# A change to a kernel

A Trainium2 kernel in raw Bass. Each change is traced through the code before it is run; then its result is given, and at the end why.

## The inputs

From the reference program:

~~~python
D_MODEL = 1024
BATCH = 1
SEQ = 256
DEPTH = 2
MIX_WIDTH = D_MODEL
ATTN_HEADS = 8
HEAD_DIM = 64
ATTN_WIDTH = ATTN_HEADS * HEAD_DIM
DILATED_PATTERNS = ((128, 1), (512, 4), (2048, 16))
QUERY_BLOCK = 128
ROPE_THETA = 500000.0
ROPE_DIM = HEAD_DIM // 4
POOL_WINDOWS = (2, 4, 8, 16)
POOL_GROUPS = len(POOL_WINDOWS)
POOL_WIDTH = MIX_WIDTH - ATTN_WIDTH
POOL_GROUP_DIM = POOL_WIDTH // POOL_GROUPS
AB_IN_WIDTH = 3 * ATTN_WIDTH + POOL_WIDTH
SGU_CHUNK = 128
SGU_GROUPS = 8
SGU_WIDTH = MIX_WIDTH
SGU_GROUP_DIM = SGU_WIDTH // SGU_GROUPS
PEER_HEADS = 8
PEER_N_KEYS = 128
PEER_EXPERTS = PEER_N_KEYS * PEER_N_KEYS
PEER_TOPK = 16
PEER_QUERY_DIM = 256
PEER_HALF_DIM = PEER_QUERY_DIM // 2
PEER_TOKEN_BLOCK = 512
N_EVEN = (DEPTH + 1) // 2
N_ODD = DEPTH // 2
RMS_EPS = 1e-6
NEG_INF = -1e30
kernel_name = "hybrid_dilated_pool_sgu_peer_encoder"
_drawn_inputs = setup_inputs
def setup_inputs(seed: int = 0) -> dict:
    key = jax.random.key(seed)
    ks = jax.random.split(key, 20)
    f32 = jnp.float32
    def nrm(k, shape, scale):
        return jax.random.normal(k, shape, f32) * scale
    return {
        "x": nrm(ks[0], (BATCH, SEQ, D_MODEL), 1.0),
        "norm_mix": 1.0 + nrm(ks[1], (DEPTH, D_MODEL), 0.02),
        "norm_ffn": 1.0 + nrm(ks[2], (DEPTH, D_MODEL), 0.02),
        "norm_final": 1.0 + nrm(ks[3], (D_MODEL,), 0.02),
        "ab_w_in": nrm(ks[4], (N_EVEN, D_MODEL, AB_IN_WIDTH), D_MODEL ** -0.5),
        "ab_w_out": nrm(ks[5], (N_EVEN, MIX_WIDTH, D_MODEL), MIX_WIDTH ** -0.5),
        "pool_w": nrm(ks[6], (N_EVEN, POOL_GROUPS, POOL_GROUP_DIM, POOL_GROUP_DIM), POOL_GROUP_DIM ** -0.5),
        "pool_scale": 1.0 + nrm(ks[7], (N_EVEN, POOL_WIDTH), 0.02),
        "c_w_in": nrm(ks[8], (N_ODD, D_MODEL, 2 * SGU_WIDTH), D_MODEL ** -0.5),
        "c_norm": 1.0 + nrm(ks[9], (N_ODD, SGU_WIDTH), 0.02),
        "c_w_s": nrm(ks[10], (N_ODD, SGU_GROUPS, SGU_CHUNK, SGU_CHUNK), SGU_CHUNK ** -0.5),
        "c_b_s": 1.0 + nrm(ks[11], (N_ODD, SGU_GROUPS, SGU_CHUNK), 0.02),
        "c_w_out": nrm(ks[12], (N_ODD, SGU_WIDTH, D_MODEL), SGU_WIDTH ** -0.5),
        "peer_w_q": nrm(ks[13], (DEPTH, D_MODEL, PEER_HEADS * PEER_QUERY_DIM), D_MODEL ** -0.5),
        "peer_sub_keys": nrm(ks[14], (DEPTH, PEER_HEADS, 2, PEER_N_KEYS, PEER_HALF_DIM), PEER_HALF_DIM ** -0.5),
        "peer_w_down": nrm(ks[15], (DEPTH, PEER_EXPERTS, D_MODEL), D_MODEL ** -0.5),
        "peer_w_up": nrm(ks[16], (DEPTH, PEER_EXPERTS, D_MODEL), PEER_HEADS ** -0.5),
    }
def setup_inputs(seed=0):
    import zlib
    import numpy as np
    out = dict(_drawn_inputs(seed))
    spreads = {}
    factors = {}
    for name, (base, spread) in spreads.items():
        noise = np.random.default_rng([zlib.crc32(name.encode()), seed]).standard_normal(out[name].shape)
        drawn = base * np.exp(spread * noise) if base else spread * noise
        out[name] = __import__('jax').numpy.asarray(drawn.astype(out[name].dtype))
    for name, factor in factors.items():
        out[name] = (out[name] * factor).astype(out[name].dtype)
    return out
~~~

## The kernel

This version passes the check below. Parts that the changes do not touch are left out, as marked.

~~~python
from contextlib import ExitStack
import numpy as np
import concourse.bass as bass
from concourse import mybir
F32 = mybir.dt.float32
F32R = mybir.dt.float32r
I32 = mybir.dt.int32
U32 = mybir.dt.uint32
ALU = mybir.AluOpType
ACT = mybir.ActivationFunctionType
AX = mybir.AxisListType
P = 128
LAYERS = 2
SEQ = 256
TILES = SEQ // P
DM = 1024
DC = DM // P
PROJ = 2048
# ... lines 19 to 21 left out
QUARTERS = 4
HEADS = 8
HD = 64
ROT = HD // 8
WINDOWS = (2, 4, 8, 16)
PATTERNS = ((128, 1), (512, 4), (2048, 16))
GROUPS = 8
RH = 8
HALVES = 2 * RH
KEYS = 128
# ... lines 32 to 35 left out
BLOCKS = KEYS
RAW = 4
WHI = 4
WLO = 2
GHS = 4
TOK = 4
TGROUPS = SEQ // TOK
IN_BLOCKS, OUT_BLOCKS, Q_BLOCKS = 16, 8, 16
MIX_BLOCKS = IN_BLOCKS + OUT_BLOCKS + Q_BLOCKS
Q_FROM = IN_BLOCKS + OUT_BLOCKS
UP_FROM = MIX_BLOCKS + BLOCKS
LAYER = UP_FROM + BLOCKS
# ... lines 48 to 54 stand in the diff
CN_AT = 3072
BS_AT = 4096
POOLM_AT = 4608
POOLED_AT = 6656
# ... lines 59 to 62 left out
PROJ_AT = 16384
QKT_AT = 20480
VN_AT = 20480
PR_AT = 22528
PT_AT = 26624
HN_AT = 30720
# ... lines 69 to 79 left out
def build_trunk(nc, x_d, gam_d, gfin_d, tab_d, ident_d, iota_d, iotac_d, lncount_d, poolm_d, poolw_d,
                pscale_d, wm_d, ws_d, bs_d, cnorm_d, subk_d, wd_d, wu_d, out_d):
    ctx = ExitStack()
    with ctx:
        def sb(name, shape, dt):
            return ctx.enter_context(nc.sbuf_tensor(name, shape, dt))
        def sem(name):
            return ctx.enter_context(nc.semaphore(name))
        arena = sb("arena", [P, BLOCKS * SEQ], F32)
        xs = sb("xs", [P, TILES, DM], F32)
# ... lines 90 to 96 left out
        ident = sb("ident", [P, P], F32)
        iota = sb("iota", [P, P], F32)
        iotac = sb("iotac", [P, CAND], F32)
        gam = sb("gam", [P, 2 * LAYERS, DC], F32)
        tab = sb("tab", [P, 2, TILES, ROT], F32)
        pscale = sb("pscale", [P, len(WINDOWS)], F32)
# ... lines 103 to 112 left out
        ps = ctx.enter_context(nc.psum_tensor("ps", [P, 8, 512], F32))
# ... lines 114 to 123 left out
        proj = at(PROJ_AT, TILES, PROJ)
        u_sb = at(PROJ_AT, TILES, DM)
        v_sb = at(PROJ_AT + TILES * DM, TILES, DM)
        vn = at(VN_AT, TILES, DM)
        qkT = at(QKT_AT, DC, SEQ)
        probs = at(PR_AT, HEADS, TILES * SEQ)
        probsT = at(PT_AT, HEADS, TILES * SEQ)
        poolm = at(POOLM_AT, TILES, len(WINDOWS), SEQ)
        pooledT = at(POOLED_AT, len(WINDOWS), SEQ)
        ws = at(WS_AT, GROUPS, P)
        cnorm = at(CN_AT, DM)
        bs = at(BS_AT, GROUPS)
        hn = at(HN_AT, TILES, DM)
# ... lines 137 to 155 left out
        hh = hT_hi[:, :].rearrange("p (c t) -> p c t", t=SEQ)
        hl = hT_lo[:, :].rearrange("p (c t) -> p c t", t=SEQ)
# ... lines 158 to 162 left out
        x_loaded = [sem(f"x_loaded{k}") for k in range(2)]
        consts_loaded, tabs_loaded = sem("consts_loaded"), sem("tabs_loaded")
        subk_loaded = sem("subk_loaded")
        sgu_loaded, gfin_loaded = sem("sgu_loaded"), sem("gfin_loaded")
        raw_full = [sem(f"raw_full{s}") for s in range(RAW)]
        out_stored = sem("out_stored")
        sumsq_done, total_done, std_done, rinv_done = (
            sem("sumsq_done"), sem("total_done"), sem("std_done"), sem("rinv_done"))
        hn_done, hT_psum = sem("hn_done"), sem("hT_psum")
        hh_done, hl_done = sem("hh_done"), sem("hl_done")
        x_ready, prime_done = sem("x_ready"), sem("prime_done")
        proj_sb = sem("proj_sb")
        pool_psum, pooled_sb, poolmix_psum = sem("pool_psum"), sem("pooled_sb"), sem("poolmix_psum")
        rot_done, qkT_psum, qkT_sb = sem("rot_done"), sem("qkT_psum"), sem("qkT_sb")
        s_psum, nmax_done, exp_done, p_done = sem("s_psum"), sem("nmax_done"), sem("exp_done"), sem("p_done")
        pT_psum, pT_sb, pv_psum = sem("pT_psum"), sem("pT_sb"), sem("pv_psum")
        vn_done, sgu_psum, gated_done = sem("vn_done"), sem("sgu_psum"), sem("gated_done")
        gT_psum = sem("gT_psum")
        qT_sb, sc_psum, sc_sb = sem("qT_sb"), sem("sc_psum"), sem("sc_sb")
        best_done, gexp_done, idg_done, idg_psum = (
# ... lines 183 to 188 stand in the diff
        iota3 = iota[:, :].unsqueeze(1).to_broadcast([P, TOK, P])
        def blocks(eng, body, first, last):
            with eng.Fori(first // RAW, last // RAW) as i:
                for j in range(RAW):
                    body(i * RAW + j, j)
        block = ctx.enter_context(nc.Block())
        @block.sync
        def _(sp):
            sp.dma_start(ident[:, :], ident_d).then_inc(consts_loaded, 16)
            sp.dma_start(gam[:, :, :], gam_d).then_inc(consts_loaded, 16)
# ... lines 199 to 247 left out
                def low_part(b, s, first=False):
                    n = b + l * LAYER
                    pool.wait_ge(whi_done, n + 1)
                    if not first:
                        pool.wait_ge(w_used, n - WLO + 1)
                    nc.gpsimd.tensor_tensor(w_lo[:, s % WLO, :], raw[:, s, :],
                                            whs[:, s].bitcast(F32), ALU.subtract).then_inc(wlo_pool, 1)
# ... lines 255 to 258 left out
        def _(act):
            norms, primes = [0], [0]
            def prime(func):
                if primes[0]:
                    act.wait_ge(prime_done, primes[0])
                nc.scalar.activation(primed[:, :], ident[:, 0:1], func).then_inc(prime_done, 1)
                primes[0] += 1
            def norm_stats(src, junk, ready, base):
                norms[0] += 1
                prime(ACT.Sqrt)
                for i in range(QUARTERS):
                    k, t = divmod(i, TILES)
                    ks = slice(k * HALF, (k + 1) * HALF)
                    if ready is not None:
                        act.wait_ge(ready, base + i + 1)
                    nc.scalar.activation(junk[:, t, ks], src[:, t, ks], ACT.Square,
                                         accum_out=sumsq[:, k, t:t + 1]).then_inc(sumsq_done, 1)
                act.wait_ge(total_done, norms[0])
                nc.scalar.activation(std[:, :], total[:, :], ACT.Sqrt).then_inc(std_done, 1)
            def high_part(n, s, first=False):
                act.wait_ge(raw_full[s], (n - s) * (16 // RAW) + 16)
                if not first:
                    act.wait_ge(w_used, n - WHI + 1)
                nc.scalar.activation(whs[:, s], raw[:, s, :], ACT.Copy).then_inc(whi_done, 1)
            def high_parts(first, last):
                blocks(act, high_part, first, last)
            def split_chunks(ready, base, bank, scale, chunks=range(DC)):
                for c in chunks:
                    act.wait_ge(ready, base + c // 2 + 1)
                    src = ps[:, bank + c // 2, c % 2 * SEQ:(c % 2 + 1) * SEQ]
                    nc.scalar.activation(hh[:, c, :], src, ACT.Copy, scale=scale(c)).then_inc(hh_done, 1)
# ... lines 290 to 312 stand in the diff
                                                 scale=rinv[:, 0, t:t + 1]).then_inc(proj_sb, 1)
                        else:
                            dst = (u_sb if f else v_sb)[:, t, k * 512:(k + 1) * 512]
# ... lines 316 to 356 stand in the diff
                    for i in range(4 * f, 4 * f + 4):
                        nc.scalar.activation(qT[:, 2 * i:2 * i + 2, :],
                                             ps[:, i, :].rearrange("p (c t) -> p c t", t=SEQ),
                                             ACT.Copy).then_inc(qT_sb, 1)
# ... lines 361 to 364 left out
                for i in range(8):
                    act.wait_ge(sc_psum, 8 * l + i + 1)
                    nc.scalar.activation(scores[:, i // 4, i % 4 * 512:(i % 4 + 1) * 512],
                                         ps[:, i, :], ACT.Copy).then_inc(sc_sb, 1)
                def take_hidden(b, s):
                    act.wait_ge(w_used, b + 1 + l * LAYER + MIX_BLOCKS)
                    nc.scalar.activation(arena[:, bass.ds(b * SEQ, SEQ)], ps[:, s, 0:SEQ],
                                         ACT.Gelu_apprx_tanh).then_inc(h_done, 1)
                def activate_hidden(b, s):
                    act.wait_ge(w_used, b + 1 + l * LAYER + MIX_BLOCKS)
                    nc.scalar.activation(ps[:, s, 0:SEQ], ps[:, s, 0:SEQ],
                                         ACT.Gelu_apprx_tanh).then_inc(h_psum, 1)
                def down(b, s):
                    high_part(b + l * LAYER + MIX_BLOCKS, s)
                    take_hidden(b - 2, (s - 2) % RAW)
# ... lines 380 to 386 left out
                act.wait_ge(best_done, l + 1)
                bb = ret[:, BEST_AT:BEST_AT + TILES * P]
                nc.scalar.activation(bb, bb, ACT.Exp).then_inc(gexp_done, 1)
                blocks(act, down, EXP_AT, G_FROM)
# ... lines 391 to 411 stand in the diff
            norm_stats(xs, hn, x_ready, 8 * LAYERS - 4)
        @block.tensor
        def _(pe):
            def mm(out, lhsT, rhs, start=True, stop=True, shared=False):
                return nc.tensor.matmul(out, lhsT, rhs, start=start, stop=stop, skip_group_check=shared)
            def transpose_tokens(src, bank, done, pairs=range(DC // 2)):
                for i in pairs:
                    for c in (2 * i, 2 * i + 1):
                        for t in range(TILES):
                            o = (c % 2) * SEQ + t * P
                            last = nc.tensor.transpose(ps[:, bank + i, o:o + P],
                                                       src[:, t, c * P:(c + 1) * P], ident[:, :])
                    last.then_inc(done, 1)
            def weights(b, l):
                pe.wait_ge(whi_done, b + 1 + l * LAYER)
                pe.wait_ge(wlo_pool, b + 1 + l * UP_FROM)
            def tokens_times_block(b, c, s, banks, first, final):
                for t in range(TILES):
                    ts = slice(t * P, (t + 1) * P)
                    for k in range(2):
                        out = ps[:, banks + 2 * t + k, :]
                        ks = slice(k * 512, (k + 1) * 512)
                        mm(out, hh[:, c, ts], whs[:, s, ks], first, False)
                        mm(out, hh[:, c, ts], w_lo[:, s % WLO, ks], False, False)
                        last = mm(out, hl[:, c, ts], whs[:, s, ks], False, final)
# ... lines 437 to 452 stand in the diff
                            pe.wait_ge(vn_done, t + 1)
# ... lines 454 to 468 stand in the diff
                        for t in range(TILES):
# ... lines 470 to 501 stand in the diff
                                v = proj[:, k, 2 * 512 + h * HD:2 * 512 + (h + 1) * HD]
# ... lines 503 to 521 stand in the diff
                    weights(Q_FROM + b, l)
                    s = b % RAW
                    for m in range(8):
                        out = ps[:, 4 * f + m // 2, m % 2 * SEQ:(m % 2 + 1) * SEQ]
# ... lines 526 to 528 left out
                        last = mm(out, w_lo[:, s % WLO, ms], hh[:, c, :], False, c == DC - 1, shared=True)
                    last.then_inc(w_used, 1)
                pe.wait_ge(subk_loaded, 16 * (l + 1))
                for t in range(TILES):
                    for n in range(HALVES):
                        if n % 4 == 0:
                            pe.wait_ge(qT_sb, 8 * l + (8 if t else max(4, n // 2 + 2)))
                        o = n % 4 * P
# ... lines 537 to 543 stand in the diff
                    elif when == "early":
                        pe.wait_ge(h_done, b - RAW + 1 + l * G_FROM)
                    else:
                        pe.wait_ge(hmul_done, b - RAW + 1 - G_FROM + l * (BLOCKS - G_FROM))
                    for c in range(DC):
                        cs = slice(c * P, (c + 1) * P)
                        out = ps[:, s, 0:SEQ]
# ... lines 551 to 556 stand in the diff
                blocks(pe, down, RAW, IDS_AT)
                pe.wait_ge(sc_sb, 8 * (l + 1))
                pe.wait_ge(idg_done, l + 1)
                for t in range(TILES):
                    nc.tensor.transpose(ps[:, 4, t * P:(t + 1) * P],
                                        ret[:, BEST_AT + t * P:BEST_AT + (t + 1) * P], ident[:, :])
                for t in range(TILES):
                    last = nc.tensor.transpose(ps[:, 4, SEQ + t * P:SEQ + (t + 1) * P], idf[:, t, :],
                                               ident[:, :])
                last.then_inc(idg_psum, 1)
                blocks(pe, down, IDS_AT, G_FROM)
                def token_gates(g, s, first=False):
# ... lines 569 to 571 left out
                    for k in range(TOK):
                        last = mm(ps[:, 4 + s, k * P:(k + 1) * P], oh2[:, s % 2, k, :], oh1g[:, s % 2, k, :])
                    last.then_inc(g_mm, 1)
                for j in range(RAW):
                    down(G_FROM + j, j)
                    token_gates(j, j, first=True)
                with pe.Fori(1, TGROUPS // RAW) as i:
# ... lines 579 to 589 stand in the diff
                for b in range(BLOCKS - RAW, BLOCKS):
                    up(b, b % RAW, final=b == BLOCKS - 1)
        @block.vector
        def _(dve):
            steps = [0]
            norms = [0]
            def step(ins):
                steps[0] += 1
                return ins.then_inc(dve_step, 1)
            def settle():
                dve.wait_ge(dve_step, steps[0])
            def norm_scale(kind):
                norms[0] += 1
                r = rinv[:, kind, :]
                dve.wait_ge(sumsq_done, QUARTERS * norms[0])
# ... lines 605 to 623 left out
            hh_seen = [0]
            def split_chunks(chunks, bank_of, scale):
                for i, c in enumerate(chunks):
                    hh_need = hh_seen[0] + (i // 2 * 2 + 2)
                    dve.wait_ge(hh_done, hh_need)
                    bank, o = bank_of(c)
                    src = ps[:, bank, o:o + SEQ]
                    if scale is None:
                        ins = nc.vector.tensor_tensor(hl[:, c, :], src, hh[:, c, :].bitcast(F32), ALU.subtract)
                    else:
                        ins = nc.vector.scalar_tensor_tensor(hl[:, c, :], src, scale(c),
                                                             hh[:, c, :].bitcast(F32), ALU.mult, ALU.subtract)
                    ins.then_inc(hl_done, 1)
                hh_seen[0] += len(chunks)
            def paired(bank):
                return lambda c: (bank + c // 2, c % 2 * SEQ)
            def add_residual(done, count, bank):
                dve.wait_ge(done, count)
                for i in range(QUARTERS):
                    k, t = divmod(i, TILES)
                    part = xs[:, t, k * HALF:(k + 1) * HALF]
                    nc.vector.tensor_tensor(part, part, ps[:, bank + 2 * t + k, :],
# ... lines 646 to 652 stand in the diff
                    for t in range(TILES):
                        dve.wait_ge(proj_sb, 2 * (t + 1))
                        qk = proj[:, t, 0:2 * 512].rearrange("p (h d) -> p h d", d=HD)
# ... lines 656 to 658 left out
                        if t:
                            dve.wait_ge(rot_done, t)
# ... lines 661 to 667 left out
                        nc.vector.tensor_tensor(t2, rot[:, 2], rot[:, 3], ALU.add).then_inc(rot_done, 1)
                    for i in range(DC // 2):
                        dve.wait_ge(qkT_psum, i + 1)
# ... lines 671 to 685 stand in the diff
                            "p (t k) -> p t k", k=SEQ), AX.X))
                        settle()
                        nc.vector.tensor_scalar(rowmax[:, h, :], rowmax[:, h, :], -1.0, None,
                                                ALU.mult).then_inc(nmax_done, 1)
                    def normalise(h):
                        dve.wait_ge(exp_done, TILES * (h + 1))
                        step(nc.vector.reciprocal(rowinv[:, h, :], rowsum[:, h, :]))
                        settle()
                        for t in range(TILES):
# ... lines 695 to 705 stand in the diff
                                                ALU.subtract).then_inc(hl_done, 1)
                    hh_seen[0] += HEADS // 2
                else:
                    norm_scale(1)
                    dve.wait_ge(sgu_loaded, 48)
                    for t in range(TILES):
                        nc.vector.scalar_tensor_tensor(vn[:, t, :], v_sb[:, t, :], rinv[:, 1, t:t + 1], cnorm,
                                                       ALU.mult, ALU.mult).then_inc(vn_done, 1)
                    for i in range(QUARTERS):
                        t, k = divmod(i, 2)
                        dve.wait_ge(sgu_psum, i + 1)
# ... lines 717 to 723 stand in the diff
                        ks = slice(k * HALF, (k + 1) * HALF)
# ... lines 725 to 732 stand in the diff
                def top16(rows):
                    for r in range(0, len(rows), 4):
                        some = rows[r:r + 4]
# ... lines 736 to 812 left out
                def low_part(b, s):
                    n = b + l * LAYER + UP_FROM
                    dve.wait_ge(whi_done, n + 1)
                    dve.wait_ge(w_used, n - WLO + 1)
                    nc.vector.tensor_tensor(w_lo[:, s % WLO, :], raw[:, s, :], whs[:, s].bitcast(F32),
                                            ALU.subtract).then_inc(wlo_dve, 1)
# ... lines 819 to 836 left out
                def hidden(b, s, gates=TGROUPS):
                    dve.wait_ge(h_psum, b - G_FROM + 1 + hiddens_before)
                    dve.wait_ge(gmul_done, gates + gates_before)
                    part = arena[:, bass.ds(b * SEQ, SEQ)]
                    nc.vector.tensor_tensor(part, part, ps[:, s, 0:SEQ], ALU.mult).then_inc(hmul_done, 1)
# ... lines 842 to 859 left out
                        turn(i * RAW + j, j)
                for g in range(TGROUPS - RAW, TGROUPS - 1):
                    turn(g, g % RAW)
# ... lines 863 to 871 stand in the diff
                                            hh[:, s, :].bitcast(F32), ALU.subtract).then_inc(ghlo_done, 1)
# ... lines 873 to 884 stand in the diff
            for i in range(QUARTERS):
                t, k = divmod(i, 2)
                ks = slice(k * HALF, (k + 1) * HALF)
                nc.vector.scalar_tensor_tensor(hn[:, t, ks], xs[:, t, ks], rinv[:, 0, t:t + 1], cnorm[:, ks],
                                               ALU.mult, ALU.mult).then_inc(hn_done, 1)
# ... lines 890 to 909 left out
def kernel(**inputs):
# ... lines 911 to 913 left out
    from concourse.bass_utils import run_bass_kernel_spmd as _run
    a = {k: _np.asarray(v) for k, v in inputs.items()}
    def column_blocks(w):
# ... lines 917 to 922 stand in the diff
        "gam": gammas.transpose(2, 0, 1),
        "gfin": _np.broadcast_to(a["norm_final"], (P, DM)),
        **shape_tables(),
# ... lines 926 to 932 stand in the diff
        "cnorm": _np.broadcast_to(a["c_norm"].reshape(DM), (P, DM)),
        "subk": a["peer_sub_keys"].reshape(LAYERS, HALVES, KEYS, P).transpose(0, 3, 1, 2),
        "wd": a["peer_w_down"].reshape(LAYERS, BLOCKS, KEYS, DC, P).transpose(0, 1, 4, 3, 2).reshape(
# ... lines 936 to 951 left out
~~~

## The check

Each version is built for the chip and then run in the instruction-level simulator with its race detector on. The run must end, and the outputs must be finite and agree with the reference within bounds. A version can fail by a data race, a semaphore race, a deadlock, NaN or inf, wrong values, a read of memory that it has not written, or a refusal by the build. The simulator fills memory that was never written with NaN and refuses most reads of bytes that still belong to an earlier tile.

## Change 1, to the kernel above

~~~diff
--- before.py
+++ after.py
@@ -48,7 +48,9 @@
 EXP_AT = 40
 IDS_AT = 44
 G_FROM = 56
-SGU_AT = 14
+MIX_BEFORE = 14
+TURN_QK = 11
+SCORE_BEFORE = (12, 15)
 G_TO = G_FROM + TGROUPS
 SUBK_AT = 0
 WS_AT = 2048
@@ -183,6 +185,7 @@
             sem("best_done"), sem("gexp_done"), sem("idg_done"), sem("idg_psum"))
         whi_done, wlo_pool, wlo_dve, w_used = sem("whi_done"), sem("wlo_pool"), sem("wlo_dve"), sem("w_used")
         h_done, h_psum, hmul_done = sem("h_done"), sem("h_psum"), sem("hmul_done")
+        chunks_free = sem("chunks_free")
         ghhi_done, ghlo_done = sem("ghhi_done"), sem("ghlo_done")
         oh_built, g_mm, gmul_done = sem("oh_built"), sem("g_mm"), sem("gmul_done")
         dve_step = sem("dve_step")
@@ -290,23 +293,21 @@
             high_part(0, 0, first=True)
             act.wait_ge(consts_loaded, 32)
             for l in range(LAYERS):
+                near, far = 4 * l, 4 - 4 * l
                 for k in range(2):
-                    split_chunks(hT_psum, 8 * l, 4, lambda c: gam[:, 2 * l, c:c + 1],
+                    split_chunks(hT_psum, 8 * l, far, lambda c: gam[:, 2 * l, c:c + 1],
                                  range(k * DC // 2, (k + 1) * DC // 2))
                     if l == 0:
-                        high_part(1 + k, 1 + k, first=True)
-                if l == 0:
-                    high_part(3, 3, first=True)
+                        for s in range(1 + 2 * k, 3 + k):
+                            high_part(s, s, first=True)
                 norm_stats(xs, hn, None, 0)
                 in_norm = norms[0]
                 def take_projection(f):
-                    if l:
-                        prime(ACT.Gelu_apprx_tanh)
                     act.wait_ge(rinv_done, in_norm)
                     act.wait_ge(w_used, l * LAYER + (f + 1) * DC)
                     for i in range(QUARTERS):
                         t, k = divmod(i, 2) if l == 0 else (i % 2, i // 2)
-                        src = ps[:, 4 * f + 2 * t + k, :]
+                        src = ps[:, (far if f else near) + 2 * t + k, :]
                         if l == 0:
                             o = f * DM + k * 512
                             nc.scalar.activation(proj[:, t, o:o + 512], src, ACT.Copy,
@@ -316,41 +317,72 @@
                             nc.scalar.activation(dst, src, ACT.Gelu_apprx_tanh,
                                                  scale=rinv[:, 0, t:t + 1]).then_inc(proj_sb, 1)
                 high_parts(l * LAYER + RAW, l * LAYER + 12)
-                take_projection(0)
-                if l:
-                    norm_stats(v_sb, vn, proj_sb, 8 * l)
-                high_parts(l * LAYER + 12, l * LAYER + 20)
-                take_projection(1)
+                def high(b):
+                    high_part(b + l * LAYER, b % RAW)
                 if l == 0:
-                    for g in range(len(WINDOWS)):
-                        act.wait_ge(pool_psum, g + 1)
-                        nc.scalar.activation(pooledT[:, g, :], ps[:, 4 + g, 0:SEQ],
-                                             ACT.Copy).then_inc(pooled_sb, 1)
-                    act.wait_ge(tabs_loaded, 112)
-                    for g in range(len(WINDOWS)):
-                        act.wait_ge(poolmix_psum, g + 1)
-                        nc.scalar.activation(hh[:, 4 + g, :], ps[:, 4 + g, SEQ:2 * SEQ], ACT.Copy,
-                                             scale=pscale[:, g:g + 1]).then_inc(hh_done, 1)
-                    def take_probsT(h):
-                        act.wait_ge(pT_psum, h + 1)
-                        nc.scalar.activation(probsT[:, h, :], ps[:, h, :], ACT.Copy).then_inc(pT_sb, 1)
-                    for h in range(HEADS):
+                    def exponents(h):
                         act.wait_ge(nmax_done, h + 1)
                         for t in range(TILES):
                             p = probs[:, h, t * SEQ:(t + 1) * SEQ]
                             nc.scalar.activation(p, p, ACT.Exp, bias=rowmax[:, h, t:t + 1],
                                                  accum_out=rowsum[:, h, t:t + 1]).then_inc(exp_done, 1)
-                        if h >= 2:
-                            take_probsT(h - 2)
-                    take_probsT(HEADS - 2)
-                    take_probsT(HEADS - 1)
+                    def take_probsT(h):
+                        act.wait_ge(pT_psum, h + 1)
+                        nc.scalar.activation(probsT[:, h, :], ps[:, h % 4, :], ACT.Copy).then_inc(pT_sb, 1)
+                    take_projection(0)
+                    prime(ACT.Exp)
+                    for b in (12, 13, 14):
+                        high(b)
+                    exponents(0)
+                    high(15)
+                    exponents(1)
+                    exponents(2)
+                    high(16)
+                    exponents(3)
+                    high(17)
+                    high(18)
+                    exponents(4)
+                    exponents(5)
+                    take_projection(1)
+                    exponents(6)
+                    high(19)
+                    take_probsT(0)
+                    take_probsT(1)
+                    exponents(7)
+                    for g in range(len(WINDOWS)):
+                        act.wait_ge(pool_psum, g + 1)
+                        nc.scalar.activation(pooledT[:, g, :], ps[:, 4 + g, 0:SEQ],
+                                             ACT.Copy).then_inc(pooled_sb, 1)
+                    for g in range(len(WINDOWS)):
+                        act.wait_ge(poolmix_psum, g + 1)
+                        nc.scalar.activation(hh[:, 4 + g, :], ps[:, 4 + g, SEQ:2 * SEQ], ACT.Copy,
+                                             scale=pscale[:, g:g + 1]).then_inc(hh_done, 1)
+                    take_probsT(2)
+                    take_probsT(3)
+                    for h in range(4, HEADS):
+                        high(16 + h)
+                        take_probsT(h)
                     for j in range(HEADS // 2):
                         act.wait_ge(pv_psum, j + 1)
                         nc.scalar.activation(hh[:, j, :], ps[:, j, 0:SEQ], ACT.Copy).then_inc(hh_done, 1)
                 else:
-                    split_chunks(gT_psum, 0, 0, lambda c: 1.0)
-                high_parts(l * LAYER + 20, l * LAYER + Q_FROM + 4)
+                    prime(ACT.Gelu_apprx_tanh)
+                    take_projection(0)
+                    norm_stats(v_sb, vn, proj_sb, 8 * l)
+                    for b in range(12, 16):
+                        high(b)
+                    prime(ACT.Gelu_apprx_tanh)
+                    for b in range(16, 19):
+                        high(b)
+                    take_projection(1)
+                    high(19)
+                    split_chunks(gT_psum, 0, near, lambda c: 1.0)
+                    for b in range(20, Q_FROM):
+                        high(b)
+                for b in range(Q_FROM, Q_FROM + 3):
+                    high(b)
                 norm_stats(xs, hn, x_ready, 8 * l)
+                high(Q_FROM + 3)
                 split_chunks(hT_psum, 8 * l + 4, 4, lambda c: gam[:, 2 * l + 1, c:c + 1])
                 def take_queries(f):
                     act.wait_ge(w_used, l * LAYER + Q_FROM + (f + 1) * DC)
@@ -391,21 +423,24 @@
                 for b in range(G_FROM, G_FROM + RAW):
                     (down if b < G_FROM + 2 else late_down)(b, b % RAW)
                 blocks(act, late_down, G_FROM + RAW, BLOCKS)
-                for b in range(2):
-                    high_part(b + l * LAYER + UP_FROM, b)
-                    activate_hidden(BLOCKS - 2 + b, RAW - 2 + b)
                 def round_hidden(b, s):
                     nc.scalar.activation(hh[:, s, :], arena[:, bass.ds(b * SEQ, SEQ)],
                                          ACT.Copy).then_inc(ghhi_done, 1)
                 def up(b, s):
                     high_part(b + l * LAYER + UP_FROM, s)
                     round_hidden(b, s)
+                high_part(l * LAYER + UP_FROM, 0)
+                activate_hidden(BLOCKS - 2, RAW - 2)
                 act.wait_ge(gmul_done, (l + 1) * TGROUPS)
+                act.wait_ge(chunks_free, l + 1)
+                round_hidden(0, 0)
+                high_part(l * LAYER + UP_FROM + 1, 1)
+                activate_hidden(BLOCKS - 1, RAW - 1)
+                round_hidden(1, 1)
+                for b in range(2, RAW):
+                    high_part(b + l * LAYER + UP_FROM, b)
+                    round_hidden(b, b)
                 act.wait_ge(hmul_done, (l + 1) * (BLOCKS - G_FROM))
-                for b in range(RAW):
-                    if b >= 2:
-                        high_part(b + l * LAYER + UP_FROM, b)
-                    round_hidden(b, b)
                 blocks(act, up, RAW, BLOCKS)
                 if l + 1 < LAYERS:
                     high_parts((l + 1) * LAYER, (l + 1) * LAYER + RAW)
@@ -437,16 +472,45 @@
                 last.then_inc(w_used, 1)
             pe.wait_ge(consts_loaded, 32)
             for l in range(LAYERS):
+                near, far = 4 * l, 4 - 4 * l
+                def transpose_halves(src, bank, done, ready, base, halves=range(2)):
+                    for k in halves:
+                        pe.wait_ge(ready, base + TILES * (k + 1))
+                        transpose_tokens(src, bank, done, range(k * DC // 4, (k + 1) * DC // 4))
+                def project(b):
+                    f, c = divmod(b, DC)
+                    pe.wait_ge(hl_done, 3 * DC * l + (DC if f else 2 * (c // 2) + 2))
+                    weights(b, l)
+                    tokens_times_block(b, c, b % RAW, far if f else near, c == 0, c == DC - 1)
+                def project_out(i, c):
+                    weights(IN_BLOCKS + i, l)
+                    tokens_times_block(IN_BLOCKS + i, c, i % RAW, far, i == 0, i == DC - 1)
                 for b in range(IN_BLOCKS):
-                    if b < 2:
+                    if b == 0 or b == 2:
+                        k = b // 2
                         if l == 0:
-                            pe.wait_ge(x_loaded[b], 16)
+                            pe.wait_ge(x_loaded[k], 16)
+                            transpose_tokens(xs, far, hT_psum, range(k * DC // 4, (k + 1) * DC // 4))
                         else:
-                            pe.wait_ge(x_ready, 8 * l - 4 + TILES * (b + 1))
-                        transpose_tokens(xs, 4, hT_psum, range(b * DC // 4, (b + 1) * DC // 4))
+                            transpose_halves(xs, far, hT_psum, x_ready, 8 * l - 4, (k,))
                     if b == 0 and l:
                         pe.wait_ge(x_ready, 8 * l)
-                    if b == SGU_AT and l:
+                    if l == 0:
+                        if b == TURN_QK:
+                            pe.wait_ge(rot_done, TILES)
+                            transpose_tokens(proj, 0, qkT_psum)
+                        elif b in SCORE_BEFORE:
+                            for h in ((0, 1, 2, 3) if b == SCORE_BEFORE[0] else (4, 5, 6, 7)):
+                                if h < 4:
+                                    pe.wait_ge(qkT_sb, DC // 2)
+                                else:
+                                    pe.wait_ge(nmax_done, h - 3)
+                                r = slice(h % 2 * HD, (h % 2 + 1) * HD)
+                                for t in range(TILES):
+                                    last = mm(ps[:, h % 4, t * SEQ:(t + 1) * SEQ],
+                                              qkT[r, h // 2, t * P:(t + 1) * P], qkT[r, 4 + h // 2, :])
+                                last.then_inc(s_psum, 1)
+                    elif b == MIX_BEFORE:
                         pe.wait_ge(sgu_loaded, 48)
                         pe.wait_ge(proj_sb, 12)
                         for t in range(TILES):
@@ -454,15 +518,26 @@
                             for k in range(2):
                                 for g in range(4 * k, 4 * k + 4):
                                     o = g % 4 * P
-                                    last = mm(ps[:, 2 * t + k, o:o + P], ws[:, g, :],
+                                    last = mm(ps[:, near + 2 * t + k, o:o + P], ws[:, g, :],
                                               vn[:, t, g * P:(g + 1) * P])
                                 last.then_inc(sgu_psum, 1)
-                    f, c = divmod(b, DC)
-                    pe.wait_ge(hl_done, 3 * DC * l + (DC if f else 2 * (c // 2) + 2))
-                    weights(b, l)
-                    tokens_times_block(b, c, b % RAW, 4 * f, c == 0, c == DC - 1)
+                    project(b)
                 if l == 0:
-                    pe.wait_ge(tabs_loaded, 112)
+                    def transpose_probs(h):
+                        pe.wait_ge(p_done, TILES * (h + 1))
+                        if h < 4:
+                            pe.wait_ge(nmax_done, h + 5)
+                        else:
+                            pe.wait_ge(pT_sb, h - 3)
+                        for k in range(TILES):
+                            for t in range(TILES):
+                                o = k * SEQ + t * P
+                                last = nc.tensor.transpose(ps[:, h % 4, o:o + P],
+                                                           probs[:, h, t * SEQ + k * P:t * SEQ + (k + 1) * P],
+                                                           ident[:, :])
+                        last.then_inc(pT_psum, 1)
+                    transpose_probs(0)
+                    transpose_probs(1)
                     pe.wait_ge(proj_sb, 2 * NB)
                     for g in range(len(WINDOWS)):
                         o = 3 * 512 + g * P
@@ -470,32 +545,18 @@
                             last = mm(ps[:, 4 + g, 0:SEQ], proj[:, t, o:o + P], poolm[:, t, g, :],
                                       t == 0, t == TILES - 1)
                         last.then_inc(pool_psum, 1)
-                    pe.wait_ge(rot_done, TILES)
-                    transpose_tokens(proj, 0, qkT_psum)
+                    transpose_probs(2)
+                    transpose_probs(3)
                     for g in range(len(WINDOWS)):
                         pe.wait_ge(pooled_sb, g + 1)
                         mm(ps[:, 4 + g, SEQ:2 * SEQ], poolw[:, g, :], pooledT[:, g, :]
                            ).then_inc(poolmix_psum, 1)
-                    pe.wait_ge(qkT_sb, DC // 2)
-                    for h in range(HEADS):
-                        if h == 4:
-                            pe.wait_ge(hl_done, DC + len(WINDOWS))
-                        r = slice(h % 2 * HD, (h % 2 + 1) * HD)
-                        for t in range(TILES):
-                            last = mm(ps[:, h, t * SEQ:(t + 1) * SEQ], qkT[r, h // 2, t * P:(t + 1) * P],
-                                      qkT[r, 4 + h // 2, :])
-                        last.then_inc(s_psum, 1)
-                    for h in range(HEADS):
-                        pe.wait_ge(p_done, TILES * (h + 1))
-                        for k in range(TILES):
-                            for t in range(TILES):
-                                o = k * SEQ + t * P
-                                last = nc.tensor.transpose(ps[:, h, o:o + P],
-                                                           probs[:, h, t * SEQ + k * P:t * SEQ + (k + 1) * P],
-                                                           ident[:, :])
-                        last.then_inc(pT_psum, 1)
+                    pe.wait_ge(hl_done, DC + len(WINDOWS))
+                    for i in range(len(WINDOWS)):
+                        project_out(i, 4 + i)
+                        transpose_probs(4 + i)
                     for j in range(HEADS // 2):
-                        pe.wait_ge(pT_sb, 2 * j + 2)
+                        pe.wait_ge(pT_sb, j + 5)
                         for h in (2 * j, 2 * j + 1):
                             r = slice(h % 2 * HD, (h % 2 + 1) * HD)
                             for k in range(TILES):
@@ -503,19 +564,16 @@
                                 last = mm(ps[r, j, 0:SEQ], v, probsT[:, h, k * SEQ:(k + 1) * SEQ],
                                           k == 0, k == TILES - 1)
                         last.then_inc(pv_psum, 1)
+                    for j in range(HEADS // 2):
+                        pe.wait_ge(hl_done, DC + len(WINDOWS) + j + 1)
+                        project_out(4 + j, j)
                 else:
-                    for k in range(2):
-                        pe.wait_ge(gated_done, TILES * (k + 1))
-                        transpose_tokens(u_sb, 0, gT_psum, range(k * DC // 4, (k + 1) * DC // 4))
+                    transpose_halves(u_sb, near, gT_psum, gated_done, 0)
                     pe.wait_ge(proj_sb, 8 * LAYERS)
-                for c in range(DC):
-                    done = DC if l == 0 else 2 * (c // 2) + 2
-                    pe.wait_ge(hl_done, DC * (3 * l + 1) + done)
-                    weights(IN_BLOCKS + c, l)
-                    tokens_times_block(IN_BLOCKS + c, c, c % RAW, 4, c == 0, c == DC - 1)
-                for k in range(2):
-                    pe.wait_ge(hn_done, QUARTERS * l + TILES * (k + 1))
-                    transpose_tokens(hn, 4, hT_psum, range(k * DC // 4, (k + 1) * DC // 4))
+                    for c in range(DC):
+                        pe.wait_ge(hl_done, DC * (3 * l + 1) + 2 * (c // 2) + 2)
+                        project_out(c, c)
+                transpose_halves(hn, 4, hT_psum, hn_done, QUARTERS * l)
                 for b in range(Q_BLOCKS):
                     f, c = divmod(b, DC)
                     pe.wait_ge(hl_done, DC * (3 * l + 2) + (DC if f else 2 * (c // 2) + 2))
@@ -537,7 +595,7 @@
                         last = mm(ps[:, 4 * t + n // 4, o:o + P], qT[:, n, t * P:(t + 1) * P], subk[:, n, :])
                         if n % 4 == 3:
                             last.then_inc(sc_psum, 1)
-                def down(b, s, when="early"):
+                def down(b, s, when="early", final=False):
                     weights(b + MIX_BLOCKS, l)
                     if when == "first":
                         pe.wait_ge(sc_sb, 8 * l + s + 1)
@@ -551,6 +609,8 @@
                         mm(out, whs[:, s, cs], hh[:, c, :], c == 0, False)
                         mm(out, whs[:, s, cs], hl[:, c, :], False, False)
                         last = mm(out, w_lo[:, s % WLO, cs], hh[:, c, :], False, c == DC - 1)
+                        if final and c == RAW - 1:
+                            last.then_inc(chunks_free, 1)
                     last.then_inc(w_used, 1)
                 for b in range(RAW):
                     down(b, b, "first")
@@ -579,11 +639,13 @@
                     for j in range(RAW):
                         down(G_FROM + i * RAW + j, j, "late")
                         token_gates(i * RAW + j, j)
-                blocks(pe, lambda b, s: down(b, s, "late"), G_TO, BLOCKS)
+                blocks(pe, lambda b, s: down(b, s, "late"), G_TO, BLOCKS - RAW)
+                for b in range(BLOCKS - RAW, BLOCKS):
+                    down(b, b % RAW, "late", final=b == BLOCKS - 1)
                 def up(b, s, first=False, final=False):
                     pe.wait_ge(wlo_dve, b + l * BLOCKS + 1)
                     pe.wait_ge(ghlo_done, b + l * BLOCKS + 1)
-                    tokens_times_block(b, s, s, 0, first, final)
+                    tokens_times_block(b, s, s, 4, first, final)
                 for b in range(RAW):
                     up(b, b, first=b == 0)
                 blocks(pe, up, RAW, BLOCKS - RAW)
@@ -646,7 +708,8 @@
                                             ALU.add).then_inc(x_ready, 1)
             dve.wait_ge(consts_loaded, 32)
             for l in range(LAYERS):
-                split_chunks(range(DC), paired(4), lambda c: gam[:, 2 * l, c:c + 1])
+                near, far = 4 * l, 4 - 4 * l
+                split_chunks(range(DC), paired(far), lambda c: gam[:, 2 * l, c:c + 1])
                 norm_scale(0)
                 if l == 0:
                     dve.wait_ge(tabs_loaded, 112)
@@ -671,15 +734,9 @@
                         nc.vector.tensor_copy(qkT[:, 2 * i:2 * i + 2, :],
                                               ps[:, i, :].rearrange("p (c t) -> p c t", t=SEQ)
                                               ).then_inc(qkT_sb, 1)
-                    for g in range(len(WINDOWS)):
-                        dve.wait_ge(hh_done, hh_seen[0] + g + 1)
-                        nc.vector.scalar_tensor_tensor(
-                            hl[:, 4 + g, :], ps[:, 4 + g, SEQ:2 * SEQ], pscale[:, g:g + 1],
-                            hh[:, 4 + g, :].bitcast(F32), ALU.mult, ALU.subtract).then_inc(hl_done, 1)
-                    hh_seen[0] += len(WINDOWS)
                     def weigh(h):
                         dve.wait_ge(s_psum, h + 1)
-                        step(nc.vector.scalar_tensor_tensor(probs[:, h, :], ps[:, h, :], HD ** -0.5,
+                        step(nc.vector.scalar_tensor_tensor(probs[:, h, :], ps[:, h % 4, :], HD ** -0.5,
                                                             lncount, ALU.mult, ALU.add))
                         settle()
                         step(nc.vector.reduce_max(rowmax[:, h, :], probs[:, h, :].rearrange(
@@ -695,11 +752,21 @@
                             p = probs[:, h, t * SEQ:(t + 1) * SEQ]
                             nc.vector.tensor_scalar(p, p, rowinv[:, h, t:t + 1], None,
                                                     ALU.mult).then_inc(p_done, 1)
-                    for h in range(HEADS):
+                    for h in range(4):
                         weigh(h)
-                        if h:
+                    for h in range(4):
+                        normalise(h)
+                    for h in range(4, HEADS):
+                        weigh(h)
+                        if h > 4:
                             normalise(h - 1)
                     normalise(HEADS - 1)
+                    for g in range(len(WINDOWS)):
+                        dve.wait_ge(hh_done, hh_seen[0] + g + 1)
+                        nc.vector.scalar_tensor_tensor(
+                            hl[:, 4 + g, :], ps[:, 4 + g, SEQ:2 * SEQ], pscale[:, g:g + 1],
+                            hh[:, 4 + g, :].bitcast(F32), ALU.mult, ALU.subtract).then_inc(hl_done, 1)
+                    hh_seen[0] += len(WINDOWS)
                     for j in range(HEADS // 2):
                         dve.wait_ge(hh_done, hh_seen[0] + j + 1)
                         nc.vector.tensor_tensor(hl[:, j, :], ps[:, j, 0:SEQ], hh[:, j, :].bitcast(F32),
@@ -717,7 +784,7 @@
                         bias = bs[:, 4 * k:4 * k + 4].unsqueeze(2).to_broadcast([P, 4, P])
                         step(nc.vector.tensor_tensor(
                             vn[:, t, k * HALF:(k + 1) * HALF].rearrange("p (g c) -> p g c", c=P),
-                            ps[:, i, :].rearrange("p (g c) -> p g c", c=P), bias, ALU.add))
+                            ps[:, near + i, :].rearrange("p (g c) -> p g c", c=P), bias, ALU.add))
                     settle()
                     for i in range(QUARTERS):
                         k, t = divmod(i, TILES)
@@ -725,8 +792,8 @@
                         dve.wait_ge(proj_sb, 12 + i + 1)
                         nc.vector.tensor_tensor(u_sb[:, t, ks], u_sb[:, t, ks], vn[:, t, ks],
                                                 ALU.mult).then_inc(gated_done, 1)
-                    split_chunks(range(DC), paired(0), None)
-                add_residual(w_used, l * LAYER + Q_FROM, 4)
+                    split_chunks(range(DC), paired(near), None)
+                add_residual(w_used, l * LAYER + Q_FROM, far)
                 dve.wait_ge(x_ready, 8 * l + 4)
                 norm_tokens()
                 split_chunks(range(DC), paired(4), lambda c: gam[:, 2 * l + 1, c:c + 1])
@@ -863,9 +930,8 @@
                 hidden(G_TO - 3, (G_TO - 3) % RAW, gates=TGROUPS - 1)
                 gate(TGROUPS - 1, (TGROUPS - 1) % RAW, hiddens=TGROUPS - 2)
                 blocks(dve, lambda b, s: hidden(b - 2, (s - 2) % RAW), G_TO, BLOCKS)
-                for b in range(2):
-                    low_part(b, b)
-                    hidden(BLOCKS - 2 + b, RAW - 2 + b)
+                low_part(0, 0)
+                hidden(BLOCKS - 2, RAW - 2)
                 def low_hidden(b, s):
                     dve.wait_ge(ghhi_done, b + l * BLOCKS + 1)
                     nc.vector.tensor_tensor(hl[:, s, :], arena[:, bass.ds(b * SEQ, SEQ)],
@@ -873,12 +939,14 @@
                 def up(b, s):
                     low_part(b, s)
                     low_hidden(b, s)
-                for b in range(RAW):
-                    if b >= 2:
-                        low_part(b, b)
-                    low_hidden(b, b)
+                low_hidden(0, 0)
+                low_part(1, 1)
+                hidden(BLOCKS - 1, RAW - 1)
+                low_hidden(1, 1)
+                for b in range(2, RAW):
+                    up(b, b)
                 blocks(dve, up, RAW, BLOCKS)
-                add_residual(w_used, (l + 1) * LAYER, 0)
+                add_residual(w_used, (l + 1) * LAYER, 4)
             dve.wait_ge(x_ready, 8 * LAYERS)
             norm_scale(0)
             dve.wait_ge(gfin_loaded, 16)
@@ -917,6 +985,8 @@
         w = w.reshape(LAYERS, DC, P, -1, DM).transpose(0, 3, 1, 2, 4)
         return w.reshape(LAYERS, -1, P, DM)
     v_first = _np.concatenate([a["c_w_in"][:, :, DM:], a["c_w_in"][:, :, :DM]], axis=2)
+    half = DM // 2
+    pooled_first = _np.concatenate([a["ab_w_out"][:, half:], a["ab_w_out"][:, :half]], axis=1)
     gammas = _np.stack([a["norm_mix"], a["norm_ffn"]], axis=1).reshape(2 * LAYERS, DC, P)
     arrays = {
         "x": a["x"].reshape(TILES, P, DM).transpose(1, 0, 2),
@@ -926,7 +996,7 @@
         "poolw": a["pool_w"][0].transpose(1, 0, 2),
         "pscale": a["pool_scale"].reshape(len(WINDOWS), P).transpose(1, 0),
         "wm": _np.concatenate([column_blocks(_np.concatenate([a["ab_w_in"], v_first])),
-                               column_blocks(_np.concatenate([a["ab_w_out"], a["c_w_out"]])),
+                               column_blocks(_np.concatenate([pooled_first, a["c_w_out"]])),
                                column_blocks(a["peer_w_q"])], axis=1),
         "ws": a["c_w_s"][0].transpose(2, 0, 1),
         "bs": a["c_b_s"][0].transpose(1, 0),
~~~

### Trace

1. Hunks in order.
- Constants: `MIX_BEFORE`, `TURN_QK`, `SCORE_BEFORE` replace `SGU_AT`. New semaphore `chunks_free`.
- ACT: projection banks become `near, far` (0,4 in layer 0; 4,0 in layer 1). `high_part` calls are interleaved with exponents, pool copies and `take_probsT` (bank `h % 4`). The `tabs_loaded` wait goes. The start of the up phase is reordered.
- PE: the second hT half moves to b=2, q/k transposes to b=11, scores to b=12 and 15. Prob transposes use `h % 4`, and pool chunks are projected out first. `down` increments `chunks_free`, and `up` uses banks 4-7.
- DVE: banks follow near/far, the order of `normalise` and the pool split changes, as does the up start.
- Host: `pooled_first`.

2. Start of layer 0. PE transposes pairs 0,1 into banks 4,5 and then runs blocks 0 and 1, which need `hl_done` 2 and `whi_done` 2. Can ACT supply them? It splits chunks 0-3 on `hT_psum` 1,2 and runs `high_part(1)`, `(2)`; block 0 was done first. At k=1 `range(3, 4)` gives slot 3. PE transposes the second half at b=2 and waits `hl_done` 4. ACT's second split waits only on those transposes. No cycle; slots 0-3 are each filled once.

3. Blocks 8-15 write banks 4-7, which still held hT. `hl_done` 8 follows every DVE read, and DVE itself waited on `hh_done`. Closed.

4. b=11: PE writes banks 0-3 after `rot_done` 2. DVE reached that through `proj_sb` 4, so ACT has read all four banks. ACT got to `take_projection(0)` after `high(11)`, which needs `w_used` 8. No need on b=11.

5. Scores at b=12: heads 0-3 wait `qkT_sb` 4, so DVE has emptied banks 0-3. At b=15 heads 4-7 wait `nmax_done` 1..4; `weigh(h)` settles its PSUM read before that increment.

6. ACT against PE, with `high(n)` needing `w_used` n-3.
- `high(12..14)` need 9, 10, 11, all before b=11.
- `exponents(0)` needs the scores after block 11, whose `whi_done` 12 exists.
- `high(15)` needs 12; `high(16)` needs 13, and block 12 has `whi_done` 13.
- `high(17)` needs 14; `high(18)` needs 15, and block 14's high part is done.
- `take_projection(1)` needs 16. Block 15's high part and `nmax_done` 4 are both available.

7. ACT against DVE. DVE order is weigh 0-3, normalise 0-3, weigh 4, weigh 5, normalise 4, weigh 6, normalise 5, weigh 7, normalise 6, normalise 7. `exponents(4)` needs `nmax_done` 5, which needs `exp_done` 8: supplied by heads 0-3. `exponents(6)` needs weigh 6, after normalise 4 and `exp_done` 10: present. `exponents(7)` needs weigh 7, after normalise 5 and `exp_done` 12: present.
ACT takes `take_probsT(0)` and `(1)` before `exponents(7)`. Their PE transposes wait `nmax_done` 5 and 6, not 8. No circle.

8. Does a prob transpose overwrite live scores? Head 0 goes to bank 0 after `nmax_done` 5, which is the read of head 4's scores. Head 3 waits 8. Heads 4-7 wait `pT_sb` 1..4, ACT's copy from the same bank.

9. Pool. PE waits `proj_sb` 2*NB; NB is in an omitted line. Since layer 0 gives 8, and the old PE used the same wait, banks 4-7 are free if NB is 4. ACT copies, then PE writes the upper half of each bank after `pooled_sb` g+1. Chunks hh 4-7 are rewritten after `w_used` 16. DVE waits `hh_done` 8+g+1; `hh_seen` is 8 then, so the count fits. `project_out(0, 4)` waits `hl_done` 12, after every read of banks 4-7.
The removed `tabs_loaded` waits: PE has `rot_done`, ACT has `nmax_done`, both issued by DVE after `dve.wait_ge(tabs_loaded, 112)`. Ordered transitively.

10. Project out. Blocks 16-19 have high parts before ACT needs them. `high(20)` needs 17, that is `project_out(0)`; `high(23)` needs 20. PE's transpose 7 waits `pT_sb` 4, given before ACT's `high(20)`. PV j waits `pT_sb` j+5: j=0 needs bank 0 (head 4) read, j=2 needs heads 4,5 and bank 2 (head 6) read, j=3 needs 8. Each is exact. Then blocks 20-23 wait `hl_done` 13..16. Accumulation in 4-7 starts at i=0 and stays open while transposes hit 0-3. The Trainium skill's PSUM page limits the bit clearing to the written bank, so nothing is lost. Host rows 512-1023 come first, matching chunks 4-7 in blocks 16-19.

11. After that, `high(24..26)` need 21, 22, 23; `norm_stats` waits for the residual, which needs 24 blocks whose high parts are done. `high(27)` needs 24. hn goes to banks 4-7 after `hn_done`, itself after all residual reads.

12. Layer 1. Transposes go to banks 0,1 at `x_ready` 6 while DVE still reads up sums in 4-7: disjoint. Block 0 writes 4-7 after `x_ready` 8. f=1 reuses 0-3 after `hl_done` 32. At b=14 SGU writes 4-7 after `proj_sb` 12, and DVE reads `near + i`. ACT `high(16)`, `(17)` need blocks 12, 13; `high(18)` needs block 14, whose `vn_done` depends on statistics already taken. `take_projection(1)` gets `w_used` 16. u transposes into 4-7 follow `gated_done`, after the settle. `project_out` to 0-3 follows `proj_sb` 16. The residual reads `far`. The first hn transposes overwrite gT in bank 4 after all hl chunks. Query banks 0-3 are written after `hn_done`. Consistent.

13. Up start. Is hh[0] rewritten while `down(127)` reads it? `chunks_free` comes from the last matmul of c=3; the TensorE page states matmuls complete in program order, so chunks 0-3 are finished. hl[0] follows through `ghhi_done`. Slots 0-3 only are used. The early `round_hidden(0)` lacks `hmul_done`, but blocks 0-3 lie below `G_FROM`, and `gmul_done` orders the gate product; hidden multiplies touch 56-127 only. The gate body is omitted.

14. Cycle there? `down(127)` needs `hmul_done` for block 123, produced in the loop through 125. DVE `low_part(0)` needs `w_used` of block 126. `hidden(126)` needs ACT's activation, issued before ACT's `chunks_free` wait. `low_part(1)` needs ACT `high(1)` and block 127. ACT waits full `hmul_done` after rounding 3; DVE `hidden(127)` needs only `activate_hidden(127)`, issued earlier. PE `up(0)` may run beside reads of bank 3: it writes 4-7. The gate banks were released before `ghlo_done`.

15. The loop split `G_TO..124` is Fori(30, 31), one trip, then 124-127 in Python: block count kept. SP and Pool orders are in omitted lines, but the block sequence they feed is unchanged.

16. Weighing. No fault was found. The riskiest new access is `round_hidden(0, 0)` overwriting hh during the last `down`, closed by `if final and c == RAW - 1: last.then_inc(chunks_free, 1)`. Residual risk lies in the omitted DMA waits and Pool order. The forecast is a pass.

Verdict before the run: it passes the check (chance of passing: 86 in 100).

### Result

The version passed the check.

## Why change 1 passed

A near version deadlocked:

~~~text
DeadlockException: Deadlock detected!
simulate(): machine quiescent with 54 timeline(s) still parked — deadlock:
  core 0 I-2027: parked on SemWait { wait: SyncWait { sync_type: semaphore, id: 128, ant_name: Some("qkT_sb"), wait_mode: sem_ge_imm, wait_value: Some(4), wait_reg: None }, receive_overhead_ns: 29 }
  core 0 I-545: parked on SemWait { wait: SyncWait { sync_type: semaphore, id: 150, ant_name: Some("w_used"), wait_mode: sem_ge_reg, wait_value: None, wait_reg: Some("Pool_tmp_529") }, receive_overhead_ns: 35 }
[cut]
~~~

From that version to this one:

~~~diff
--- before.py
+++ after.py
@@ -49,7 +49,7 @@
 IDS_AT = 44
 G_FROM = 56
-SGU_AT = 14
-QKT_AT = 11
-SCORES_AT = (12, 15)
+MIX_BEFORE = 14
+TURN_QK = 11
+SCORE_BEFORE = (12, 15)
 G_TO = G_FROM + TGROUPS
 SUBK_AT = 0
@@ -497,9 +497,9 @@
                         pe.wait_ge(x_ready, 8 * l)
                     if l == 0:
-                        if b == QKT_AT:
+                        if b == TURN_QK:
                             pe.wait_ge(rot_done, TILES)
                             transpose_tokens(proj, 0, qkT_psum)
-                        elif b in SCORES_AT:
-                            for h in ((0, 1, 2, 3) if b == SCORES_AT[0] else (4, 5, 6, 7)):
+                        elif b in SCORE_BEFORE:
+                            for h in ((0, 1, 2, 3) if b == SCORE_BEFORE[0] else (4, 5, 6, 7)):
                                 if h < 4:
                                     pe.wait_ge(qkT_sb, DC // 2)
@@ -511,5 +511,5 @@
                                               qkT[r, h // 2, t * P:(t + 1) * P], qkT[r, 4 + h // 2, :])
                                 last.then_inc(s_psum, 1)
-                    elif b == SGU_AT:
+                    elif b == MIX_BEFORE:
                         pe.wait_ge(sgu_loaded, 48)
                         pe.wait_ge(proj_sb, 12)
~~~

The easiest break is the insertion of `transpose_tokens(proj, 0, qkT_psum)` into the projection loop. It must run at one value of `b` below 16 and before the scores, which wait for `qkT_sb` to reach 4.

`TURN_QK = 11` and `if b == TURN_QK:` ensure this. The four pairs then raise `qkT_psum` to 4, DVE copies them, and the scores at 12 can start.

The near version wrote `QKT_AT = 11`, but the printed constants later hold `QKT_AT = 20480`, the arena offset used by `qkT = at(QKT_AT, DC, SEQ)`. By Python's rule the later module assignment wins, so `b == QKT_AT` is false for every `b` from 0 to 15. No transpose is issued, DVE never passes its first `qkT_psum` wait, and PE stops at `pe.wait_ge(qkT_sb, DC // 2)`. That is 4, the value in the message for `qkT_sb`. The Pool wait on `w_used` is likely downstream, since PE completes no further block.

The deciding rule comes from the code and Python name binding; the message confirms the starved wait. The other renames follow the same pattern, but no printed line shows a collision for them.

On a chip. No chip run of this version is shown, and a pass in the simulator leaves that open.

The trace in hindsight. The forecast was right. Steps 4 to 7 carry the reordering: scores, exponents and normalise follow each other without a cycle. They assume the b=11 branch fires; step 1 lists the new constants, yet no step compares them with the offsets already named, which is where the near version failed.

False: step 14, "needs only `activate_hidden(127)`". `hidden` also has `dve.wait_ge(gmul_done, gates + gates_before)`. The conclusion stands, as ACT had already waited for all gate products of that layer.

Step 9 assumed NB is 4 from a left-out line. Steps 13 and 15 left the gate body and the SP and Pool orders open. The pass settles those doubts for the simulator only.

To carry over. When a change adds a module constant that selects a loop trip, search the whole file for a later assignment of that name and confirm that the branch fires on some trip. A branch that never fires starves every wait on its increments.
